# A change to a kernel

A Trainium2 kernel in raw Bass. Each change is traced through the code before it is run; then its result is given, and at the end why.

## The inputs

From the reference program:

~~~python
D_MODEL = 1024
BATCH = 1
SEQ = 256
DEPTH = 1
GRID_W = 64
CTX_LEN = 256
FNET_DIM = 512
FNET_GROUPS = 4
FNET_GROUP_DIM = FNET_DIM // FNET_GROUPS
HG_DIM = 512
HG_HEADS = 4
HG_HEAD_DIM = HG_DIM // HG_HEADS
HG_CHUNK = 16
D_FF = 2816
CONV_K = 3
N_MOD = 6
EPS = 1e-6
OFF_FNET = 0
OFF_Q = OFF_FNET + FNET_DIM
OFF_FF = OFF_Q + HG_DIM
OFF_FB = OFF_FF + HG_DIM
OFF_I = OFF_FB + HG_DIM
OFF_G = OFF_I + HG_DIM
OFF_GA = OFF_G + HG_DIM
OFF_GB = OFF_GA + D_MODEL
IN_DIM = OFF_GB + D_MODEL
N_MEM = 256
MIX_WIDTH = D_MODEL
POOL_WIDTH = MIX_WIDTH // 2
POOL_GROUPS = 4
POOL_GROUP_DIM = POOL_WIDTH // POOL_GROUPS
POOL_WINDOWS = (2, 4, 8, 16)
GLA_VALUE_WIDTH = MIX_WIDTH - POOL_WIDTH
GLA_KEY_WIDTH = GLA_VALUE_WIDTH // 2
GLA_HEADS = 4
GLA_DK = GLA_KEY_WIDTH // GLA_HEADS
GLA_DV = GLA_VALUE_WIDTH // GLA_HEADS
GLA_GATE_RANK = 16
GLA_GATE_NORMALIZER = 16.0
GLA_CHUNK = 64
OFF_Q_2 = POOL_WIDTH
OFF_K = OFF_Q_2 + GLA_KEY_WIDTH
OFF_V = OFF_K + GLA_KEY_WIDTH
def setup_inputs(seed=0):
    out = dict(first_inputs(seed))
    for name, value in second_inputs(seed + 1).items():
        if name != "x":
            out[name + "_2"] = value
    return out
def setup_inputs(seed=0):
    import zlib
    import numpy as np
    out = dict(_drawn_inputs(seed))
    spreads = {}
    factors = {'ctx': 3.802,
     'c_ctx': 3.253,
     'hg_lb': 8.0,
     'hg_onorm_g': 3.762,
     'ffn_conv_b': 7.614,
     'gk_b_2': 3.334,
     'gla_norm_w_2': 2.92,
     'norm_xattn_w_2': 8.0,
     'norm_mem_w_2': 6.968,
     'ffn_conv_b_2': 45.449,
     'norm_ffn_w_2': 8.0}
    for name, (base, spread) in spreads.items():
        noise = np.random.default_rng([zlib.crc32(name.encode()), seed]).standard_normal(out[name].shape)
        drawn = base * np.exp(spread * noise) if base else spread * noise
        out[name] = jnp.asarray(drawn.astype(out[name].dtype))
    for name, factor in factors.items():
        out[name] = (out[name] * factor).astype(out[name].dtype)
    return out
~~~

## The kernel

This version passes the check below. Parts that the changes do not touch are left out, as marked.

~~~python
import itertools
import numpy as np
import concourse.bass as bass
from concourse import mybir
from contextlib import ExitStack
F32 = mybir.dt.float32
F32R = mybir.dt.float32r
U8 = mybir.dt.uint8
ALU = mybir.AluOpType
ACT = mybir.ActivationFunctionType
AX = mybir.AxisListType.X
KT = 8
L = 256
NFF = 22
RAW = 4
HL = 4
MEM0 = 16512
EPS = 1e-6
# ... lines 19 to 28 left out
KTILES = {"wk": 8, "wv": 8, "w_in_t": 8, "w_in": 8, "w_a": 4, "w_b": 4, "w_out": 8, "up": 8, "down": 8, "w_in2": 8,
          "w_in2_t": 8, "w_out2": 8, "wq": 8, "wo": 8, "up2": 8, "down2": 8}
IN_Q, IN_FF, IN_G, IN_GA = 4, 8, 20, 24
DLAG = 3
GRING = 4
# ... lines 34 to 36 left out
CENTRE1, TAPS1 = 2, (1, 0)
SCAN = ["diag0", "diag1"] + [(v, s) for v in range(7) for s in range(2)] + ["far0", "far1"]
PAIRS = [(s, m, p) for s in range(2) for m in (8, 9) for p in range(2)] + ["last0", "last1"]
ATT = [("scores", 0)]
# ... lines 41 to 55 stand in the diff
    return [i - DLAG] if i >= DLAG else []
def chunk_list():
    out = []
    def one(name, n, k0=0, k1=None):
# ... lines 60 to 63 left out
    def ffn(up, down, beside=()):
        for i in range(NFF):
            one(up, i)
            one(up, i + NFF)
            for n in behind(down == "down2", i):
# ... lines 69 to 80 left out
    for kind, n in FILL:
# ... lines 82 to 116 left out
NCH = len(CHUNKS)
INDEX = {(name, n, k0): j for j, (name, n, k0, _) in enumerate(CHUNKS)}
def ch(name, n, k0=0):
    return INDEX[name, n, k0]
# ... lines 121 to 123 left out
    for j, (name, n, _, _) in enumerate(CHUNKS):
# ... lines 125 to 128 left out
        elif name in ("up", "down", "up2", "down2") or (name == "wk" and n in (4, 5)) or (name == "wv" and n < 2):
# ... lines 130 to 136 left out
        elif name in ("w_a", "w_b") or (name == "w_out" and n == 0):
# ... lines 138 to 147 left out
    def up(self, event):
        assert self.order[self.n] == event, (event, self.order[self.n])
        self.n += 1
        return self.sem
# ... lines 152 to 154 left out
    def up(self):
        self.n += 1
        return self.sem
# ... lines 158 to 160 left out
    def wait_ge(self, signal, event):
        if signal is None:
            return
        value = event if isinstance(signal, Steps) else signal.at[event]
        if self.passed.get(id(signal), 0) < value:
            self.e.wait_ge(signal.sem, value)
            self.passed[id(signal)] = value
class Ring:
    def __init__(self, n):
        self.until, self.n, self.slot = [(None, None)] * n, 0, {}
    def take(self, key, signal, event):
        assert key not in self.slot, key
        i = self.n % len(self.until)
        self.n += 1
        free, self.until[i] = self.until[i], (signal, event)
        self.slot[key] = i
        return i, free
# ... lines 178 to 180 left out
def program(nc, D):
    with ExitStack() as ctx:
        M = {}
        def put(name, kb, shape, dt=F32):
            M[name] = nc.alloc_sbuf_tensor_at(name, shape, dt, offset=MEM0 + int(kb * 1024))
# ... lines 186 to 216 left out
        Z = 94
# ... lines 218 to 279 left out
        put("q128", Z + 80.5, [128, 2, 128])
        put("V2", Z + 81.5, [128, 2, 512])
        put("rg", Z + 85.5, [128, 4, L])
        put("A2", Z + 89.5, [128, 2, 4, L])
# ... lines 284 to 289 stand in the diff
        banks = [psum[:, i, :] for i in range(8)]
        def signal(name, events=(0,), step=1):
            return Signal(ctx.enter_context(nc.semaphore(f"s_{name}")), events, step)
        def landed(name, events=(0,)):
            return signal(f"l_{name}", events, 16)
        class S:
            vec, conv, ident, msk, dft, mem = (landed(n) for n in ("vec", "conv", "ident", "msk", "dft", "mem"))
            poolw, gkw, invc = (landed(n) for n in ("poolw", "gkw", "invc"))
            crow = landed("crow", ("c", "ctx"))
            sc = [landed(f"sc{k}") for k in range(KT)]
            x = [landed(f"x{i}") for i in range(2)]
            ctx = [landed(f"ctx{i}") for i in range(2)]
# ... lines 302 to 310 stand in the diff
            state = signal("state", range(2))
            score = signal("score", SCAN)
# ... lines 313 to 319 stand in the diff
            hi = signal("hi", range(NCH))
            rowc = signal("rowc", ("crow", "cs", "cb", "arow0"))
            sqx = signal("sqx", range(8))
            lbe = signal("lbe")
            root = signal("root", NORMS)
            by_row = signal("by_row", ("x", "rsd", "w_out2", "wo"))
# ... lines 326 to 335 left out
            sqo = signal("sqo", ("h0", "h1", "g0", "g1"))
            fm = signal("fm", [("PP", g) for g in range(4)] + [("hi", g) for g in range(4)])
            ybh = signal("ybh", range(2))
            memx = signal("memx", [(v, k) for k in MEM_ORDER for v in ("sq", "scaled", "hi")])
            mh = signal("mh", range(8))
            sqr = signal("sqr", [(name, j) for name in RESIDUALS for j in range(8)])
            kT = signal("kT", range(8))
            half = signal("half", [(i, v) for i in range(NFF) for v in range(2)])
# ... lines 344 to 346 left out
            gh = signal("gh", FPAIRS)
            xh = signal("xh", [(name, j) for name in AHEAD for j in range(8)])
            expz = signal("expz", ("exp", "ln", "eG", "enG", "eD"))
            V2 = signal("V2", range(2))
# ... lines 351 to 356 stand in the diff
            oh = signal("oh", range(4))
            const = signal("const", ("ones", "cst", "fgm"))
            lb = signal("lb", ("less", "lb"))
            ada = signal("ada", list(range(8)) + list(range(16, 48)))
            both = signal("both")
            inv = signal("inv", NORMS)
# ... lines 363 to 376 left out
            fml = signal("fml", range(4))
            ga = signal("ga", range(8))
            ybl = signal("ybl", range(2))
            gb = signal("gb", range(8))
# ... lines 381 to 387 stand in the diff
            glu = signal("glu", FPAIRS)
            gl = signal("gl", FPAIRS)
            xl = signal("xl", [(name, j) for name in AHEAD for j in range(8)])
            raw2 = signal("raw2", [16, 4, 5, 6, 7, 0, 1, 2, 3, 12, 13, 14, 15])
# ... lines 392 to 400 left out
            qT = signal("qT", range(8))
            prob = signal("prob", [(v, h) for h in range(4) for v in ("max", "prob")])
            ol = signal("ol", range(4))
# ... lines 404 to 409 stand in the diff
            xr = signal("xr", range(KT))
            mask = signal("mask")
            summ = signal("summ", MEM_ORDER[1:])
            mnl = signal("mnl", MEM_ORDER)
            zero = signal("zero", ("ones", 0))
        own_dve = Steps(ctx.enter_context(nc.semaphore("s_own_dve")))
        vec, ident, ones, cst, xT = M["vec"], M["ident"], M["ones"], M["cst"], M["xT"]
        raw, whi, wlo = M["raw"], M["whi"], M["wlo"]
        lin_ring, aux_ring = Ring(4), Ring(4)
        def col(name, i=0, n=1):
            return vec[:, VOFF[name] + i:VOFF[name] + i + n]
        def lin_bank(key):
            return banks[lin_ring.slot[key]]
        def aux_bank(key):
            return banks[4 + aux_ring.slot[key]]
# ... lines 425 to 427 left out
        def lo(j):
            return (S.lo_dve if LOW_BY[j] == "dve" else S.lo_pool), j
# ... lines 430 to 433 left out
        def rc(key):
            a, b = RC[key]
            return M["rc"][:, a:b]
# ... lines 437 to 460 left out
        def down_at(f, j):
            return aux_bank(("down", f, j // 2))[:, (j % 2) * L:(j % 2) * L + L]
# ... lines 463 to 484 left out
        def sq_user(key, signal, event):
            sq_free[key] = sq_ring.take(key, signal, event)[1]
        def ht_user(key, signal, event):
            ht_free[key] = ht_ring.take(key, signal, event)[1]
        def mem_user(k):
            if k != MEM_ORDER[0]:
                sq_user(("memsq", k), S.summ, k)
            sq_user(("mem", k), S.mnl, k)
        for j in range(8):
            sq_user(("ff", j), S.fk, ("f", j))
        for h in range(4):
            sq_user(("q", h), S.qx, h)
        for n in range(2):
            sq_user(("heads", 0, n), S.total, f"h{n}")
        for k in (3, 4, 5, 6, 7):
            mem_user(k)
        for name in RESIDUALS:
            if name == "w_out2":
                for n in range(2):
                    sq_user(("heads", 1, n), S.total, f"g{n}")
# ... lines 505 to 513 stand in the diff
        for g in range(4):
            ht_user(("pooled", g), S.ctl, g)
        def sq_at(key):
            return M["sq"][:, sq_ring.slot[key], :]
        def ht_at(key):
            return M["ht"][:, ht_ring.slot[key], 0:L]
        def pe(e):
            w = Engine(e)
            def weights(c):
                return tuple(x[:, c % HL, :].rearrange("p (k n) -> p k n", k=8) for x in (whi, wlo))
            def lin(name, n, ps, x, free=(None, None), beside=None, late=False):
                c = ch(name, n)
                wh, wl = weights(c)
                xh, xl, high, high_event, low, low_event = x
                w.wait_ge(*free)
                w.wait_ge(S.hi, c)
                for k in range(KTILES[name]):
                    w.wait_ge(high, high_event(k))
                    e.matmul(ps, wh[:, k, :], xh(k), start=k == 0, stop=False)
                    if not late:
                        w.wait_ge(*lo(c))
# ... lines 535 to 539 left out
                if late:
                    w.wait_ge(*lo(c))
                    for k in range(KTILES[name]):
                        t = e.matmul(ps, wl[:, k, :], xh(k), start=False, stop=k == KTILES[name] - 1)
                t.then_inc(S.chunk.up(c))
            def lins(columns, x, lag):
                xh, xl, high, high_event, low, low_event = x
                cs = [ch(name, n) for name, n, _, _ in columns]
                for c, (_, _, _, free) in zip(cs, columns):
                    w.wait_ge(*free)
                    w.wait_ge(S.hi, c)
                for k in range(KT + lag):
# ... lines 552 to 558 left out
                    if k >= lag:
                        for c, (_, _, ps, _) in zip(cs, columns):
                            w.wait_ge(*lo(c))
                            t = e.matmul(ps, weights(c)[1][:, k - lag, :], xh(k - lag), start=False,
                                         stop=k - lag == KT - 1)
                            if k - lag == KT - 1:
                                t.then_inc(S.chunk.up(c))
            def lin_parts(columns, x, cut, between=None, one_bank=False):
                xh, xl, high, high_event, low, low_event = x
                for part in (range(cut), range(cut, KT)):
                    for name, n, ps, free in columns:
                        c = ch(name, n)
                        wh, wl = weights(c)
                        w.wait_ge(*free)
                        w.wait_ge(S.hi, c)
# ... lines 574 to 579 left out
                        w.wait_ge(*lo(c))
                        for k in part:
                            t = e.matmul(ps, wl[:, k, :], xh(k), start=False, stop=k == KT - 1, skip_group_check=one_bank)
                        if part[-1] == KT - 1:
                            t.then_inc(S.chunk.up(c))
                        elif between and name == columns[0][0] and n == columns[0][1]:
                            between()
            def lin_tok(name, n, outs, x, frees):
                xh, xl, high, high_event, low, low_event = x
                for half in range(2):
                    c = ch(name, 2 * n + half)
                    wh, wl = (v[:, c % HL, :].rearrange("p (k n) -> p k n", n=256) for v in (whi, wlo))
                    w.wait_ge(S.hi, c)
                    for m in range(2 * len(outs)):
# ... lines 594 to 597 left out
                        for k4 in range(4):
                            k = 4 * half + k4
                            w.wait_ge(high, high_event(k))
                            e.matmul(ps, xh(k)[:, sl], wh[:, k4, :], start=k == 0 and m % 2 == 0, stop=False,
                                     skip_group_check=True)
                            w.wait_ge(low, low_event(k))
                            e.matmul(ps, xl(k)[:, sl], wh[:, k4, :], start=False, stop=False, skip_group_check=True)
                        w.wait_ge(*lo(c))
                        for k4 in range(4):
                            k = 4 * half + k4
                            t = e.matmul(ps, xh(k)[:, sl], wl[:, k4, :], start=False, stop=k == KT - 1,
                                         skip_group_check=True)
                    t.then_inc(S.chunk.up(c))
            def lin_rows(name, chunks, last, outs, x, frees, ready):
                xh, xl, high, high_event, low, low_event = x
                for n in chunks:
                    c = ch(name, n)
                    wh, wl = (v[:, c % HL, :].rearrange("p (k n) -> p k n", n=512) for v in (whi, wlo))
# ... lines 616 to 642 left out
            def spread(key, bank):
                w.wait_ge(S.inv, key)
                for i in range(rc(key).shape[1]):
                    t = e.matmul(bank[:, i * 128:i * 128 + 128], rc(key)[:, i:i + 1].broadcast_to((128, 128)),
                                 ident[:, :], start=True, stop=True)
                t.then_inc(S.spread.up(key))
# ... lines 649 to 660 left out
            for h in range(2):
                slot, _ = lin_ring.take(("rows", h), *((S.arow1, 0) if h else (S.rowc, "arow0")))
                rows.append(banks[slot])
            for who, ring, first in ((0, lin_ring, 0), (1, aux_ring, 4)):
                w.wait_ge(S.const, "cst")
                w.wait_ge(S.rowc, "crow")
                for half in range(2):
                    slot, _ = ring.take(("row", who, half), S.ada, 7)
# ... lines 669 to 689 left out
            slot, _ = aux_ring.take("turned", S.mod, "amul")
# ... lines 691 to 859 left out
            def lin_wide(name, n, ps, free, beside=None):
                c = ch(name, n)
                wh, wl = weights(c)
                w.wait_ge(*free)
                w.wait_ge(S.hi, c)
                for k in range(KT):
                    w.wait_ge(S.xh, ("wo", k))
                    w.wait_ge(S.xl, ("wo", k))
# ... lines 868 to 871 left out
                w.wait_ge(*lo(c))
                for k in range(KT):
                    t = e.matmul(ps[:, 0:L], wl[:, k, :], M["h2"][:, k, 0, :], start=False, stop=k == KT - 1,
                                 skip_group_check=True)
                t.then_inc(S.chunk.up(c))
# ... lines 877 to 890 left out
            def slab(f, down, k):
                c = ch(down, k)
                wh, wl = weights(c)
                gh, gl = M["gh"][:, k % GRING, :], M["gl"][:, k % GRING, :]
                w.wait_ge(S.hi, c)
                w.wait_ge(S.gh, (f, k))
                for j in range(8):
                    if k == 0 and j % 2 == 0:
                        _, free = aux_ring.take(("down", f, j // 2), S.xnew, (down, j + 1))
                        w.wait_ge(*free)
                    ps = down_at(f, j)
                    e.matmul(ps, wh[:, j, :], gh, start=k == 0 and j % 2 == 0, stop=False, skip_group_check=True)
                    w.wait_ge(*lo(c))
                    e.matmul(ps, wl[:, j, :], gh, start=False, stop=False, skip_group_check=True)
                    w.wait_ge(S.gl, (f, k))
                    t = e.matmul(ps, wh[:, j, :], gl, start=False, stop=k == NFF - 1, skip_group_check=True)
                    if k == NFF - 1 and j in (1, 3, 5):
                        t.then_inc(S.summed.up((f, j)))
                t.then_inc(S.chunk.up(c))
            def slabs(f, down, ks):
                for k in ks:
                    w.wait_ge(S.hi, ch(down, k))
                    w.wait_ge(S.gh, (f, k))
                for j in range(8):
                    ps = down_at(f, j)
                    for k in ks:
                        c = ch(down, k)
                        wh, wl = weights(c)
                        gh, gl = M["gh"][:, k % GRING, :], M["gl"][:, k % GRING, :]
                        e.matmul(ps, wh[:, j, :], gh, start=False, stop=False, skip_group_check=True)
                        w.wait_ge(*lo(c))
                        e.matmul(ps, wl[:, j, :], gh, start=False, stop=False, skip_group_check=True)
                        w.wait_ge(S.gl, (f, k))
                        t = e.matmul(ps, wh[:, j, :], gl, start=False, stop=k == NFF - 1, skip_group_check=True)
                        if j == 7:
# ... lines 926 to 931 stand in the diff
                if i >= DLAG:
                    slab(0, "down", i - DLAG)
            slab(0, "down", NFF - 3)
            mem_key(4)
            slabs(0, "down", (NFF - 2, NFF - 1))
            mem_key(5)
            hm = ahead("down")
            for n in (16, 4, 5, 6):
                ring, first = (aux_ring, 4) if n in (16, 4) else (lin_ring, 0)
                slot, free = ring.take(("w_in2", n), S.raw2, n)
                lin("w_in2", n, banks[first + slot][:, 0:L], hm, free)
            means("down", M["ssum"][:, 0, :], 4, S.sums, ("down", 7), (S.by_row, "rsd"))
            slot, free = lin_ring.take(("w_in2", 7), S.raw2, 7)
            lin("w_in2", 7, banks[slot][:, 0:L], hm, free, lambda: spread("rsd", aux_bank("down")[:, L:2 * L]))
# ... lines 946 to 1063 left out
            residual("wo", of("oh", "ol", S.oh, lambda k: k // 2, S.ol, lambda k: k // 2), 2, 6, lambda: mix(3))
            order = [(lin_ring.n + i) % 4 for i in range(4)]
            gate_slots, gate_ring = order[:3], Ring(3)
            gate_ring.until = [lin_ring.until[s] for s in gate_slots]
            last_free = lin_ring.until[order[3]]
# ... lines 1069 to 1087 stand in the diff
            def splits(upto):
                for j in range(at[0], min(upto, NCH)):
                    name, n, k0, k1 = CHUNKS[j]
                    w.wait_ge(S.w[j % RAW], j)
                    if j >= HL:
                        w.wait_ge(S.chunk, j - HL)
                    e.activation(whi[:, j % HL, 0:(k1 - k0) * 128], raw[:, j % RAW, 0:(k1 - k0) * 128],
                                 ACT.Copy).then_inc(S.hi.up(j))
                    at[0] = j + 1
            def root(key, mean, eps=0):
                e.activation(rc(key), mean, ACT.Sqrt, bias=cst[:, eps:eps + 1]).then_inc(S.root.up(key))
            def by_row(key, out, bank):
                w.wait_ge(S.spread, key)
                e.activation(out, bank, ACT.Copy).then_inc(S.by_row.up(key))
            def sqrt_next():
                e.activation(cst[:, 2:3], cst[:, 1:2], ACT.Sqrt)
            def squares(name, j, src, gain=None):
                out = M["ssum"][:, 0, :]
                w.wait_ge(S.xnew, (name, j))
                if j:
                    w.wait_ge(*sq_free[name, j])
                    out = sq_at((name, j))
                t = e.activation(out[:, 0:L], src, ACT.Square)
                if gain is not None:
                    t = e.activation(out[:, L:2 * L], src, ACT.Square, scale=gain)
                t.then_inc(S.sqr.up((name, j)))
            def mem_step(k):
                memT, first = M["memT"], k == MEM_ORDER[0]
                w.wait_ge(S.mem, 0)
# ... lines 1117 to 1121 left out
                e.activation(out[:, 0:L], memT[:, k, :], ACT.Square).then_inc(S.memx.up(("sq", k)))
                w.wait_ge(*sq_free["mem", k])
                ht = sq_at(("mem", k))[:, 0:L]
                e.activation(ht, memT[:, k, :], ACT.Copy,
                             scale=col("norm_mem_w_2", k)).then_inc(S.memx.up(("scaled", k)))
                w.wait_ge(S.memx, ("scaled", k))
                e.activation(M["mnh"][:, k, :], ht, ACT.Copy).then_inc(S.memx.up(("hi", k)))
            def mem_key(j):
                splits(ch("wk", j) + HL)
                w.wait_ge(S.chunk, ch("wk", j))
                w.wait_ge(S.ada, 47)
                e.activation(M["kT"][:, j, :], lin_bank(("wk", j))[:, 0:L], ACT.Copy).then_inc(S.kT.up(j))
            def mem_value(n):
                splits(ch("wv", 2 * n) + HL)
                splits(ch("wv", 2 * n + 1) + HL)
                w.wait_ge(S.chunk, ch("wv", 2 * n + 1))
                w.wait_ge(S.inv, "mem")
                for m in range(2):
                    e.activation(M["vM"][:, m, n * 256:n * 256 + 256], lin_bank(("wv", n))[:, m * 256:m * 256 + 256],
                                 ACT.Copy, scale=rc("mem")[:, m:m + 1]).then_inc(S.vM.up((n, m)))
            cs, lbs, crow = M["cs"], M["lbs"], M["crow"]
            e.dma_start(crow[:, 0, :], D["c_row"]).then_inc(S.crow.up("c"), 16)
            e.dma_start(crow[:, 1, :], D["cc_row"]).then_inc(S.crow.up("ctx"), 16)
# ... lines 1145 to 1148 left out
            e.activation(cs[:, :, 1], col("c_ctx", 0, 8), ACT.Silu).then_inc(S.rowc.up("cs"))
            for i in range(8):
                w.wait_ge(S.x[i // 4], 0)
                w.wait_ge(S.ctx[i // 4], 0)
                e.activation(M["sqs"][:, i, :].rearrange("p (v t) -> p v t", v=2), M["xc"][:, :, i, :],
                             ACT.Square).then_inc(S.sqx.up(i))
                if i == 3:
                    w.wait_ge(S.rows, "cb")
                    e.activation(M["cb"][:, :], row_of(0), ACT.Copy).then_inc(S.rowc.up("cb"))
            w.wait_ge(S.const, "cst")
            sqrt_next()
            w.wait_ge(S.total, "x")
# ... lines 1161 to 1165 left out
            e.activation(M["arow"][:, 0:512], lin_bank(("rows", 0))[0:2, :], ACT.Copy).then_inc(S.rowc.up("arow0"))
            splits(2)
            for k in range(KT):
                w.wait_ge(S.scaled, k)
                e.activation(ht_bank(k)[:, L:2 * L], M["xr"][:, k, L:2 * L], ACT.Identity, scale=M["amul"][:, k, 1:2],
                             bias=M["mod"][:, k, 1:2]).then_inc(S.scaled_ctx.up(k))
                w.wait_ge(S.scaled_ctx, k)
                e.activation(M["hch"][:, k, :], ht_bank(k), ACT.Copy).then_inc(S.hch.up(k))
# ... lines 1174 to 1176 left out
            for j in range(8):
                c = ch("w_in", IN_FF + j)
                splits(c + HL)
                w.wait_ge(S.chunk, c)
                w.wait_ge(*sq_free["ff", j])
                e.activation(sq_at(("ff", j)), lin_bank(("ff", j))[:, :], ACT.Sigmoid).then_inc(S.sgf.up(j))
            for n in range(4, 8):
                splits(ch("w_in_t", n) + HL)
            for m in range(4):
                w.wait_ge(*((S.tokens, ("V", m)) if m < 3 else (S.chunk, ch("w_in_t", 7))))
                e.activation(M["V"][:, m, :], lin_bank(("V", m))[:, :], ACT.Copy).then_inc(S.V.up(m))
# ... lines 1188 to 1201 left out
            def near(v):
# ... lines 1203 to 1205 left out
                for odd in range(2):
                    out, src = (x.rearrange("p h (n a c) -> p (h n) a c", a=2, c=1 << v)[:, :, odd, :]
# ... lines 1208 to 1280 left out
            for k in range(KT):
                w.wait_ge(S.hn, k)
                e.activation(M["h2h"][:, k, :], ht_at(("hn", k)), ACT.Identity,
                             bias=M["mod"][:, 24 + k, 0:1]).then_inc(S.h2h.up(k))
# ... lines 1285 to 1288 left out
            def residual(name):
                if name != "down":
                    splits(ch(name, 0) + HL)
                for j in range(8):
# ... lines 1293 to 1297 left out
                    if name in AHEAD:
# ... lines 1299 to 1302 left out
                        e.activation(M["h2h"][:, j, :], xT[:, j, :], ACT.Copy,
                                     scale=gain_of(name)(j)).then_inc(S.xh.up((name, j)))
# ... lines 1305 to 1334 left out
            def ffn(f, up, down):
                w.wait_ge(S.conv, 0)
                for i in range(NFF):
# ... lines 1338 to 1353 left out
                    for half in range(2):
# ... lines 1355 to 1357 left out
                        e.activation(acc_at(t), z_at(f, t), ACT.Identity, scale=conv_weight(f, n, centred(f)),
                                     bias=conv_bias(f, n)).then_inc(S.acc0.up((f, t)))
# ... lines 1360 to 1381 left out
            e.activation(az[:, :], az[:, :], ACT.Exp, scale=-1.0).then_inc(S.expz.up("exp"))
            w.wait_ge(S.expz, "exp")
            e.activation(az[:, :], az[:, :], ACT.Ln, bias=cst[:, 1:2]).then_inc(S.expz.up("ln"))
# ... lines 1385 to 1387 left out
            e.activation(eG[:, :], M["cs2"][:, :], ACT.Exp, scale=1.0 / 16).then_inc(S.expz.up("eG"))
            e.activation(enG[:, :], M["cs2"][:, :], ACT.Exp, scale=-1.0 / 16).then_inc(S.expz.up("enG"))
            w.wait_ge(S.logg, "rest")
            e.activation(eD[:, :], M["lg"][:, :], ACT.Exp, scale=1.0 / 16).then_inc(S.expz.up("eD"))
# ... lines 1392 to 1395 left out
            w.wait_ge(S.inv, "rsd")
            for m in range(2):
                w.wait_ge(*((S.chunk, ch("w_in2_t", 3)) if m else (S.tokens, "V2")))
                e.activation(M["V2"][:, m, :], lin_bank(("V2", m))[:, :], ACT.Copy,
                             scale=rc("rsd")[:, m:m + 1]).then_inc(S.V2.up(m))
            for h in range(4):
                if h == 3:
                    for g in range(4):
                        w.wait_ge(S.pooled, g)
                        e.activation(M["cth"][:, g, :], ht_at(("pooled", g)), ACT.Copy).then_inc(S.cth.up(g))
# ... lines 1406 to 1411 left out
            for h in range(4):
                w.wait_ge(S.yb, (1, h))
                e.activation(M["cth"][:, 4 + h, :], M[("zb", "az")[h // 2]][:, (h % 2) * L:(h % 2) * L + L],
                             ACT.Copy).then_inc(S.cth.up(4 + h))
# ... lines 1416 to 1419 left out
            def turn(h):
# ... lines 1421 to 1423 left out
                e.activation(M["PT"][:, h % 2, :], aux_bank(("turned", h))[:, :], ACT.Copy).then_inc(S.PT.up(h))
            def mix(h):
                w.wait_ge(S.att, ("mix", h))
                e.activation(M["oh"][:, 2 * h:2 * h + 2, :].rearrange("p a b -> p (a b)"), lin_bank(("mix", h))[:, :],
                             ACT.Copy).then_inc(S.oh.up(h))
            for h in range(4):
                splits(ch("wq", 2 * h) + HL)
                if h == 0:
                    w.wait_ge(S.total, "w_out2")
# ... lines 1433 to 1446 left out
                for s in range(2):
                    t = e.activation(M["E"][:, h % 2, s * L:s * L + L], ps[:, s * L:s * L + L], ACT.Exp, scale=1.0 / 16,
                                     bias=M["sm"][:, 8 + 2 * h + s:9 + 2 * h + s],
                                     accum_out=M["sm"][:, 16 + 2 * h + s:17 + 2 * h + s])
# ... lines 1451 to 1453 left out
            mem_value(3)
            turn(3)
            mix(3)
# ... lines 1457 to 1472 stand in the diff
                return own_dve.up()
            def tt(out, a, b, op):
                return e.tensor_tensor(out, a, b, op)
            def stt(out, a, s, b, o1, o2):
                return e.scalar_tensor_tensor(out=out, in0=a, scalar=s, in1=b, op0=o1, op1=o2)
            at = [0]
            def los(upto):
                for j in range(at[0], min(upto, NCH)):
                    if LOW_BY[j] == "dve":
                        w.wait_ge(S.hi, j)
                        low_half(e, j).then_inc(S.lo_dve.up(j))
                    at[0] = j + 1
            def inverse(key):
                w.wait_ge(S.root, key)
                e.reciprocal(rc(key), rc(key)).then_inc(S.inv.up(key))
# ... lines 1488 to 1498 left out
            def add_squares(name, j, n=L):
                if j == 0:
                    return
                acc = M["ssum"][:, 0, 0:n]
                w.wait_ge(S.sqr, (name, j))
                if j > 1:
                    w.wait_ge(S.sums, (name, j - 1))
                tt(acc, acc, sq_at((name, j))[:, 0:n], ALU.add).then_inc(S.sums.up((name, j)))
            lbs = M["lbs"]
            e.memset(ones[:, 1:2], 1.0 / 128)
            e.memset(ones[:, 0:1], 1.0 / 1024).then_inc(S.const.up("ones"))
# ... lines 1510 to 1531 left out
            tt(turned, turned, col("ada_b", 8, 8).unsqueeze(2).broadcast_to(two), ALU.add).then_inc(own())
# ... lines 1533 to 1537 left out
            for k in range(KT + 2):
                if k < KT:
                    w.wait_ge(*ht_bank_free[k])
                    w.wait_ge(S.xr, k)
                    e.tensor_scalar(ht_bank(k)[:, 0:L], M["xr"][:, k, 0:L], amul[:, k, 0:1], mod[:, k, 0:1], ALU.mult,
                                    ALU.add).then_inc(S.scaled.up(k))
# ... lines 1544 to 1548 left out
            tt(lbs[:, 0:4], lbs[:, 4:8], lbs[:, 8:12], ALU.add).then_inc(own())
# ... lines 1550 to 1554 left out
            e.tensor_scalar(lbs[:, 16:20], lbs[:, 12:16], -1.0, 1.0, ALU.mult, ALU.add).then_inc(S.lb.up("lb"))
            f, kk, qx, Q2 = M["f"], M["kk"], M["qx"], M["Q2"]
            w.wait_ge(S.hcl, 7)
            for j in range(8):
# ... lines 1559 to 1561 left out
                e.tensor_scalar(f[:, :, d, h, :], sq_at(("ff", j)).rearrange("p (w t) -> p w t", w=2),
                                lbs[:, 16 + h:17 + h], lbs[:, 12 + h:13 + h], ALU.mult,
                                ALU.add).then_inc(S.fk.up(("f", j)))
                w.wait_ge(S.fk, ("f", j))
                e.tensor_scalar(kk[:, :, d, h, :], f[:, :, d, h, :], -1.0, 1.0, ALU.mult,
                                ALU.add).then_inc(S.fk.up(("k", j)))
# ... lines 1568 to 1716 left out
            rs = aux_bank("w_out")[:, 0:L]
# ... lines 1718 to 1743 left out
            def ffn(f, up):
                others = TAPS1 if f else TAPS2
                for i in range(NFF):
# ... lines 1747 to 1758 left out
                    for tap in others:
                        for n, t in tiles:
                            dst, src = shifted(f, acc_at(t), z_at(f, t), tap)
# ... lines 1762 to 1823 left out
            rsd, ps = M["rsd0"][:, :], aux_bank("down")
            los(ch("w_in2", 5) + HL)
            w.wait_ge(S.total, "down")
            e.tensor_copy(rc("rs1"), ps[:, 0:2]).then_inc(own())
# ... lines 1828 to 1928 left out
            def second_x():
                w.wait_ge(S.xl, ("down", 7))
                w.wait_ge(S.spread, "rs1")
# ... lines 1932 to 1940 left out
            for h in range(4):
                buf = (zb, az)[h // 2][:, (h % 2) * L:(h % 2) * L + L]
                w.wait_ge(S.on, (1, h))
                w.wait_ge(S.spread, f"g{h // 2}")
# ... lines 1945 to 1952 left out
            w.wait_ge(S.spread, "mem")
# ... lines 1954 to 1958 left out
            w.wait_ge(S.by_row, "w_out2")
# ... lines 1960 to 1963 left out
            for h in range(4):
                for n in (2 * h, 2 * h + 1):
                    los(ch("wq", n) + HL)
                    w.wait_ge(S.chunk, ch("wq", n))
                    tt(M["qT"][:, n, :], lin_bank(("wq", n))[:, 0:L], M["rsd1"][:, :], ALU.mult).then_inc(S.qT.up(n))
                mx, nm, su, inv = (M["sm"][:, 8 * i + 2 * h:8 * i + 2 * h + 2] for i in range(4))
# ... lines 1970 to 1978 left out
                e.reciprocal(inv, su).then_inc(own())
                w.wait_ge(own_dve, own_dve.n)
                for s in range(2):
                    t = e.tensor_scalar(E[:, s * L:s * L + L], E[:, s * L:s * L + L], inv[:, s:s + 1], None, ALU.mult)
# ... lines 1983 to 1986 left out
            los(ch("wv", 7) + HL)
            low_mix(3)
            residual("wo")
# ... lines 1990 to 2006 stand in the diff
            def los(upto):
                for j in range(at[0], min(upto, NCH)):
                    if LOW_BY[j] == "pool":
                        w.wait_ge(S.hi, j)
# ... lines 2011 to 2013 left out
            for i in range(1, 8):
# ... lines 2015 to 2017 left out
                e.tensor_tensor(ssx, ssx, M["sqs"][:, i, :], ALU.add).then_inc(S.ssx.up(i))
# ... lines 2019 to 2026 left out
            def mem_low(k):
                if k != MEM_ORDER[0]:
# ... lines 2029 to 2033 left out
                    e.tensor_tensor(acc, acc, sq_at(("memsq", k))[:, 0:L], ALU.add).then_inc(S.summ.up(k))
                w.wait_ge(S.memx, ("hi", k))
# ... lines 2036 to 2043 left out
            w.wait_ge(S.xnew, ("down", 7))
# ... lines 2045 to 2047 left out
            e.memset(M["rm"][:, :, :], 1.0).then_inc(S.zero.up("ones"))
            w.wait_ge(S.zero, "ones")
            e.memset(M["rm"][:, :, 0:1], 0.0).then_inc(S.zero.up(0))
            los(NCH)
        def sync(e):
            w = Engine(e)
            at = [0]
            def loads(upto):
                for j in range(at[0], min(upto, NCH)):
                    name, n, k0, k1 = CHUNKS[j]
                    if j >= RAW:
                        w.wait_ge(*lo(j - RAW))
                    e.dma_start(raw[:, j % RAW, 0:(k1 - k0) * 128],
                                D[name][n, :, k0 * 128:k1 * 128]).then_inc(S.w[j % RAW].up(j), 16)
                    at[0] = j + 1
            def ada(j):
                slot, buf = ada_at(j)
                e.dma_start(buf, D["adaT"][j, :, :]).then_inc(S.ada_in[slot].up(j), 16)
            def scale(k):
                e.dma_start(M["ada_sc"][:, k, :], D["ada"][k, :, :]).then_inc(S.sc[k].up(0), 16)
            def tokens(i):
                s = slice(4 * i, 4 * i + 4)
                e.dma_start(xT[:, s, :], D["xT"][:, s, :]).then_inc(S.x[i].up(0), 16)
                e.dma_start(M["ctxT"][:, s, :], D["ctxT"][:, s, :]).then_inc(S.ctx[i].up(0), 16)
            e.dma_start(vec[:, 0:NVEC1], D["vec"][:, 0:NVEC1]).then_inc(S.vec.up(0), 16)
            tokens(0)
            tokens(1)
            e.dma_start(ident[:, :], D["ident"]).then_inc(S.ident.up(0), 16)
# ... lines 2076 to 2086 left out
            e.dma_start(M["maskf"][:, :], D["mask"]).then_inc(S.msk.up(0), 16)
            e.dma_start(M["dft"][:, :], D["dft"]).then_inc(S.dft.up(0), 16)
            e.dma_start(vec[:, NVEC1:NVEC], D["vec"][:, NVEC1:NVEC]).then_inc(S.conv.up(0), 16)
# ... lines 2090 to 2104 left out
            for fill in BESIDE:
                for kind, n in fill:
                    loads(last_chunk(kind, n) + HL + RAW)
                ada_next()
            loads(ch(*LAST_IN) + HL + RAW)
            for _ in range(3):
                ada_next()
            w.wait_ge(S.heads, (0, 1))
            e.dma_start(M["memT"][:, :, :], D["memT"]).then_inc(S.mem.up(0), 16)
            for _ in range(5):
                ada_next()
            loads(ch("down", NFF - 1) + HL + RAW)
            w.wait_ge(S.xnew, ("down", 7))
            w.wait_ge(S.xh, ("down", 7))
# ... lines 2119 to 2128 stand in the diff
        def _(e):
            pe(e)
        @block.scalar
        def _(e):
            act(e)
        @block.vector
        def _(e):
            dve(e)
        @block.gpsimd
        def _(e):
            pool(e)
        @block.sync
        def _(e):
            sync(e)
def constants():
# ... lines 2144 to 2148 left out
    scale = 1.0 / np.sqrt(L * 128.0)
# ... lines 2150 to 2162 left out
def kernel(**inputs):
# ... lines 2164 to 2187 left out
    w_in2 = np.concatenate([w2[:, 0:1536], w2[:, 1552:2064], w2[:, 1536:1552],
                            np.zeros((1024, 112), np.float32)], axis=1)
    arrays = {
        "vec": np.ascontiguousarray(np.concatenate([columns(n, w) for n, w in VEC], axis=1)),
        "xT": tokens(x["x"]), "ctxT": tokens(x["ctx"]), "memT": tokens(x["mem_2"]),
        "pool_w": np.ascontiguousarray(x["pool_w_2"][0].transpose(1, 0, 2).reshape(128, 512)),
        "gk_w2": np.ascontiguousarray(x["gk_w2_2"][0]),
        "wk": blocks(x["xattn_wkv_2"][0][:, 0:1024]), "wv": blocks_t(x["xattn_wkv_2"][0][:, 1024:2048]),
        "ada": np.ascontiguousarray(x["ada_w"][0][:, 1024:2048].reshape(8, 128, 1024)),
        "c_row": np.ascontiguousarray(x["c"]), "cc_row": np.ascontiguousarray(x["c_ctx"].reshape(1, 1024)),
        "adaT": np.ascontiguousarray(x["ada_w"][0].T.reshape(48, 128, 1024)),
        "w_in_t": blocks_512(np.concatenate([x["w_in"][0][:, 0:512], x["w_in"][0][:, 2048:2560]], axis=1)),
        "w_in2_t": blocks_512(w2[:, 1024:1536]), "w_in": blocks(x["w_in"][0]),
        "w_a": blocks(x["w_a"][0]), "w_b": blocks(x["w_b"][0]), "w_out": blocks(x["w_out"][0]),
# ... lines 2202 to 2214 stand in the diff
~~~

## The check

Each version is built for the chip and then run in the instruction-level simulator with its race detector on. The run must end, and the outputs must be finite and agree with the reference within bounds. A version can fail by a data race, a semaphore race, a deadlock, NaN or inf, wrong values, a read of memory that it has not written, or a refusal by the build. The simulator fills memory that was never written with NaN and refuses most reads of bytes that still belong to an earlier tile.

## Change 1, to the kernel above

~~~diff
--- before.py
+++ after.py
@@ -41,15 +41,15 @@
 for _h in range(1, 4):
     ATT += [("turned", _h - 1), ("scores", _h), ("mix", _h - 1)]
 ATT += [("turned", 3), ("mix", 3)]
-RESIDUALS = ("w_out", "down", "w_out2", "wo", "down2")
+RESIDUALS = ("w_out", "down", "w_out2", "wo")
 AHEAD = ("down", "w_out2", "wo")
 FTILES = [(f, t) for f in range(2) for t in range(2 * NFF)]
 FPAIRS = [(f, i) for f in range(2) for i in range(NFF)]
 ADA_OF = [[j] + ([j + 6] if j < 2 else []) for j in range(6)] + [list(range(16 + j, 48, 3)) for j in range(3)]
 NVEC1 = VOFF["ffn_conv_b"]
-NORMS = ("x", "h0", "h1", "w_out", "mem", "rsd", "rs1", "g0", "g1", "w_out2", "wo", "down2")
+NORMS = ("x", "h0", "h1", "w_out", "mem", "rsd", "rs1", "g0", "g1", "w_out2", "wo", "y0", "y1")
 RC = {"x": (0, 4), "h0": (4, 8), "h1": (8, 12), "w_out": (12, 14), "mem": (14, 16), "rsd": (16, 18), "rs1": (18, 20),
-      "g0": (20, 24), "g1": (24, 28), "w_out2": (28, 30), "wo": (30, 32), "down2": (32, 34)}
+      "g0": (20, 24), "g1": (24, 28), "w_out2": (28, 30), "wo": (30, 32), "y0": (32, 33), "y1": (33, 34)}
 def behind(f, i):
     if f and i >= NFF - 2:
         return [NFF - 2 - DLAG, NFF - 1 - DLAG] if i == NFF - 1 else []
@@ -284,6 +284,10 @@
         put("oh", Z + 16, [128, 8, L], F32R)
         put("ol", Z + 24, [128, 8, L], F32R)
         put("qT", Z + 32, [128, 8, L])
+        put("fw", Z + 52, [128, 1024])
+        put("yt", 12, [128, 4, 512])
+        put("ysq", Z + 56, [128, 512])
+        put("ysum", 11.984375, [128, 4])
         put("E", Z + 40, [128, 2, 512])
         put("PT", Z + 44, [128, 2, 512])
         psum = ctx.enter_context(nc.psum_tensor("bank", [128, 8, 512], F32))
@@ -302,9 +306,10 @@
             ada_in = [landed(f"ada{s}", ADA_OF[s]) for s in range(9)]
             w = [landed(f"w{s}", range(s, NCH, RAW)) for s in range(RAW)]
             out = landed("out", range(4))
+            fw = landed("fw")
             chunk = signal("chunk", range(NCH))
-            summed = signal("summed", [(f, j) for f in range(2) for j in (1, 3, 5)])
-            total = signal("total", ("x", "h0", "h1", "w_out", "mem", "down", "g0", "g1", "w_out2", "wo", "down2"))
+            summed = signal("summed", [(0, j) for j in (1, 3, 5)] + [(1, b) for b in range(3)])
+            total = signal("total", ("x", "h0", "h1", "w_out", "mem", "down", "g0", "g1", "w_out2", "wo"))
             rows = signal("rows", ("cb", "cbx", "rows", "turned"))
             tokens = signal("tokens", [("V", m) for m in range(3)] + ["fnet", "V2"])
             keyT = signal("keyT", range(4))
@@ -313,7 +318,7 @@
             heads = signal("heads", [(f, n) for f in range(2) for n in range(2)])
             dft_mm = signal("dft_mm", [("tok", g) for g in range(4)] + [("dim", g) for g in range(4)])
             gate_low = signal("gate_low")
-            spread = signal("spread", ("x", "h0", "h1", "w_out", "rsd", "rs1", "g0", "g1", "mem", "w_out2", "wo", "down2"))
+            spread = signal("spread", ("x", "h0", "h1", "w_out", "rsd", "rs1", "g0", "g1", "mem", "w_out2", "wo"))
             pair = signal("pair", PAIRS)
             mixed = signal("mixed", range(4))
             att = signal("att", ATT)
@@ -351,6 +356,7 @@
             cth = signal("cth", range(8))
             rgs = signal("rgs", range(4))
             xg = signal("xg", range(8))
+            ysq = signal("ysq", range(4))
             vM = signal("vM", [(n, m) for n in range(4) for m in range(2)])
             soft = signal("soft", range(4))
             PT = signal("PT", range(4))
@@ -381,7 +387,7 @@
             merged = signal("merged", range(8))
             ml = signal("ml", range(8))
             xnew = signal("xnew", [(name, j) for name in RESIDUALS for j in range(8)])
-            sums = signal("sums", [(name, j) for name in RESIDUALS for j in range(1, 8) if name != "down2" or j < 6])
+            sums = signal("sums", [(name, j) for name in RESIDUALS for j in range(1, 8)])
             hn = signal("hn", range(8))
             h2l = signal("h2l", range(8))
             taps = signal("taps", FTILES)
@@ -404,6 +410,7 @@
             value = signal("value", range(NFF))
             z2 = signal("z2", range(NFF))
             y = signal("y", range(4))
+            ys = signal("ys", range(2))
             lo_dve = signal("lo_dve", [j for j in range(NCH) if LOW_BY[j] == "dve"])
             lo_pool = signal("lo_pool", [j for j in range(NCH) if LOW_BY[j] == "pool"])
             ssx = signal("ssx", range(1, 8))
@@ -505,9 +512,7 @@
             for j in range(8):
                 if name == "w_out" and j < 3:
                     mem_user(j)
-                if name == "down2" and j > 5:
-                    sq_user((name, j), S.total, name)
-                elif j:
+                if j:
                     sq_user((name, j), S.sums, (name, j))
         for k in range(8):
             ht_user(("hn", k), S.h2l, k)
@@ -926,6 +931,35 @@
                             t.then_inc(S.chunk.up(c))
                     if j in (1, 3, 5):
                         t.then_inc(S.summed.up((f, j)))
+            def y_at(b):
+                return aux_bank(("down", 1, b))
+            def slab_rows(ks):
+                for k in ks:
+                    w.wait_ge(S.hi, ch("down2", k))
+                    w.wait_ge(S.gh, (1, k))
+                for b in range(4):
+                    m, half = b // 2, b % 2
+                    tile, cols = slice(m * 128, m * 128 + 128), slice(half * 512, half * 512 + 512)
+                    if ks[0] == 0:
+                        _, free = aux_ring.take(("down", 1, b), S.y, b)
+                        w.wait_ge(*free)
+                        w.wait_ge(S.xnew, ("wo", 7))
+                        for j in range(4):
+                            e.matmul(y_at(b)[:, j * 128:j * 128 + 128], xT[:, 4 * half + j, tile], ident[:, :],
+                                     start=j == 0, stop=False, is_transpose=True, skip_group_check=True)
+                    for k in ks:
+                        c = ch("down2", k)
+                        wh, wl = whi[:, c % HL, cols], wlo[:, c % HL, cols]
+                        gh, gl = M["gh"][:, k % GRING, tile], M["gl"][:, k % GRING, tile]
+                        e.matmul(y_at(b), gh, wh, start=False, stop=False, skip_group_check=True)
+                        w.wait_ge(S.gl, (1, k))
+                        e.matmul(y_at(b), gl, wh, start=False, stop=False, skip_group_check=True)
+                        w.wait_ge(*lo(c))
+                        t = e.matmul(y_at(b), gh, wl, start=False, stop=k == NFF - 1, skip_group_check=True)
+                        if b == 3:
+                            t.then_inc(S.chunk.up(c))
+                    if ks[-1] == NFF - 1 and b < 3:
+                        t.then_inc(S.summed.up((1, b)))
             x = of("h2h", "h2l", S.h2h, lambda k: k, S.h2l, lambda k: k)
             for i in range(NFF):
                 up_pair(0, "up", i, x)
@@ -1069,19 +1103,9 @@
             for i in range(NFF):
                 second_pair(i, gate_ring, banks[order[3]])
                 for n in behind(1, i):
-                    slab(1, "down2", n)
-            slab(1, "down2", NFF - 3)
-            slabs(1, "down2", (NFF - 2, NFF - 1))
-            slot, free = aux_ring.take("down2", S.y, 3)
-            w.wait_ge(*free)
-            parts = [(M["ssum"][:, 0, :], S.sums, 5)] + [(sq_at(("down2", j)), S.sqr, j) for j in (6, 7)]
-            for src, signal, j in parts:
-                w.wait_ge(signal, ("down2", j))
-                for i in range(2):
-                    t = e.matmul(banks[4 + slot][:, i:i + 1], src[:, i * 128:i * 128 + 128], ones[:, 0:1],
-                                 start=j == 5 and i == 0, stop=j == 7, skip_group_check=True)
-            t.then_inc(S.total.up("down2"))
-            spread("down2", aux_bank("down2"))
+                    slab_rows((n,))
+            slab_rows((NFF - 3,))
+            slab_rows((NFF - 2, NFF - 1))
         def act(e):
             w = Engine(e)
             at = [0]
@@ -1457,16 +1481,18 @@
             residual("wo")
             ffn(1, "up2", "down2")
             splits(NCH)
-            def gained(j):
-                e.activation(M["xg"][:, j, :], xT[:, j, :], ACT.Copy, scale=col("norm_final_w_2", j)).then_inc(S.xg.up(j))
             sqrt_next()
-            for j in range(8):
-                squares("down2", j, xT[:, j, :])
-            gained(0)
-            w.wait_ge(S.total, "down2")
-            root("down2", aux_bank("down2")[:, 0:2])
-            for j in range(1, 8):
-                gained(j)
+            for b in range(4):
+                w.wait_ge(*((S.summed, (1, b)) if b < 3 else (S.chunk, ch("down2", NFF - 1))))
+                if b:
+                    w.wait_ge(S.ysq, b - 1)
+                e.activation(M["ysq"][:, :], aux_bank(("down", 1, b))[:, :], ACT.Square,
+                             accum_out=M["ysum"][:, b:b + 1]).then_inc(S.ysq.up(b))
+                if b % 2:
+                    w.wait_ge(S.ysq, b)
+                    w.wait_ge(S.ys, b // 2)
+                    e.activation(rc(f"y{b // 2}"), M["ysum"][:, b:b + 1], ACT.Sqrt, scale=1.0 / 1024,
+                                 bias=M["ysum"][:, b - 1:b]).then_inc(S.root.up(f"y{b // 2}"))
         def dve(e):
             w = Engine(e)
             def own():
@@ -1990,17 +2016,18 @@
             inverse("wo")
             w.wait_ge(S.by_row, "wo")
             ffn(1, "up2")
-            for j in range(8):
-                w.wait_ge(*((S.summed, (1, j | 1)) if j < 6 else (S.chunk, ch("down2", NFF - 1))))
-                tt(xT[:, j, :], down_at(1, j), xT[:, j, :], ALU.add).then_inc(S.xnew.up(("down2", j)))
-                if 0 < j < 7:
-                    add_squares("down2", j - 1)
-            inverse("down2")
-            w.wait_ge(S.spread, "down2")
-            rs = aux_bank("down2")[:, 0:L].unsqueeze(1).broadcast_to((128, 2, L))
-            for n in range(4):
-                w.wait_ge(S.xg, 2 * n + 1)
-                tt(xT[:, 2 * n:2 * n + 2, :], M["xg"][:, 2 * n:2 * n + 2, :], rs, ALU.mult).then_inc(S.y.up(n))
+            for m in range(2):
+                part = M["ysum"][:, 2 * m:2 * m + 1]
+                w.wait_ge(S.ysq, 2 * m)
+                e.tensor_scalar(part, part, 1.0 / 1024, EPS, ALU.mult, ALU.add).then_inc(S.ys.up(m))
+                inverse(f"y{m}")
+                w.wait_ge(S.inv, f"y{m}")
+                w.wait_ge(S.fw, 0)
+                w.wait_ge(S.summed, (1, 2))
+                w.wait_ge(S.ysq, 2 * m + 1)
+                for b in (2 * m, 2 * m + 1):
+                    stt(M["yt"][:, b, :], aux_bank(("down", 1, b))[:, :], rc(f"y{m}"),
+                        M["fw"][:, (b % 2) * 512:(b % 2) * 512 + 512], ALU.mult, ALU.mult).then_inc(S.y.up(b))
         def pool(e):
             w = Engine(e)
             at = [0]
@@ -2119,10 +2146,14 @@
             e.dma_start(M["poolw"][:, :], D["pool_w"]).then_inc(S.poolw.up(0), 16)
             e.dma_start(M["gkw"][:, :], D["gk_w2"]).then_inc(S.gkw.up(0), 16)
             e.dma_start(M["invc"][:, :], D["invc"]).then_inc(S.invc.up(0), 16)
+            loads(ch("up2", 1) + RAW)
+            w.wait_ge(S.xnew, ("wo", 7))
+            e.dma_start(M["fw"][:, :], D["final_row"]).then_inc(S.fw.up(0), 16)
             loads(NCH)
-            for n in range(4):
-                w.wait_ge(S.y, n)
-                e.dma_start(D["out"][:, 2 * n:2 * n + 2, :], xT[:, 2 * n:2 * n + 2, :]).then_inc(S.out.up(n), 16)
+            for b in range(4):
+                w.wait_ge(S.y, b)
+                e.dma_start(D["out"][b // 2, :, (b % 2) * 512:(b % 2) * 512 + 512],
+                            M["yt"][:, b, :]).then_inc(S.out.up(b), 16)
             w.wait_ge(S.out, 3)
         block = ctx.enter_context(nc.Block())
         @block.tensor
@@ -2202,13 +2233,14 @@
         "up": blocks(x["ffn_up"][0]), "down": np.ascontiguousarray(x["ffn_down"][0].reshape(NFF, 128, 1024)), "w_in2": blocks(w_in2),
         "w_out2": blocks(x["w_out_2"][0]), "wq": blocks(x["xattn_wq_2"][0]), "wo": blocks(x["xattn_wo_2"][0]),
         "up2": blocks(x["ffn_w_up_2"][0]), "down2": np.ascontiguousarray(x["ffn_w_down_2"][0].reshape(NFF, 128, 1024)),
+        "final_row": np.ascontiguousarray(np.broadcast_to(x["norm_final_w_2"].reshape(1, 1024), (128, 1024))),
         **constants(),
     }
     nc = bacc.Bacc("TRN2", target_bir_lowering=False, num_devices=1)
     D = {n: nc.dram_tensor(f"in_{n}", a.shape, mybir.dt.from_np(a.dtype), kind="ExternalInput").ap()
          for n, a in arrays.items()}
-    D["out"] = nc.dram_tensor("out_y", (128, 8, L), F32, kind="ExternalOutput").ap()
+    D["out"] = nc.dram_tensor("out_y", (2, 128, 1024), F32, kind="ExternalOutput").ap()
     program(nc, D)
     r = run_bass_kernel_spmd(nc, [{f"in_{n}": a for n, a in arrays.items()}], core_ids=[0])
     y = r.results[0]["out_y"]
-    return np.ascontiguousarray(y.transpose(2, 1, 0).reshape(1, L, 1024))
+    return np.ascontiguousarray(y.reshape(1, L, 1024))
~~~

### Trace

1. The hunks, in order.
 - `RESIDUALS` drops "down2". `NORMS` and `RC` replace it with y0 (column 32) and y1 (column 33).
 - New SBUF: `fw` at Z+52 (4 KiB), `yt` at 12 (8 KiB), `ysq` at Z+56 (2 KiB), `ysum` at 11.984375 (16 bytes).
 - Semaphores: `fw`, `ysq` and `ys` are new; `summed` gets (1,0..2); `total`, `spread` and `sums` lose down2.
 - The `sq` ring loses the down2 users.
 - PE gains `y_at` and `slab_rows`; the down2 calls change and the final mean and spread go.
 - ACT: the squares and gains become four Square passes with `accum_out` and two Sqrt passes.
 - DVE: the residual add and final scale become `ys`, inverse and four `stt`.
 - Sync: a `fw` load, and four token-major output DMAs.
 - Host: `final_row`, output shape (2, 128, 1024), plain reshape.

2. Event lists. Is any event raised out of its list's order? `summed` is (0,1),(0,3),(0,5),(1,0),(1,1),(1,2). The first three still come from `slabs(0, ...)`, and the last three from `slab_rows` with `ks[-1] == NFF - 1 and b < 3`. Root goes wo, y0, y1, as in `NORMS`. `sums` now covers j 1..7 for the four remaining residuals, and the old down2 waits (`sums` 5, `sqr` 6 and 7, `total`, `spread`) disappear with their increments. `S.xg` keeps its declaration; its printed users go. The order closes.

3. The `sq` ring. The removed users came last in `RESIDUALS`, so no earlier slot number or free condition moves.

4. Trips of `slab_rows`. `behind(1, i)` gives 0 at i=3, 7 at i=10, nothing at i=20, and 17, 18 at i=21. Then 19 and the pair (20, 21) follow. Every k from 0 to 21 occurs once. `t.then_inc(S.chunk.up(c))` is reached at b=3 only, for k=20 before k=21. `chunk` therefore rises in chunk order and only after all four banks have read that weight slot and that `gh` slot. PE matmuls complete in program order, so releasing either slot there is sound.

5. Shapes and arithmetic. For b=1: m=0, tile 0:128, cols 512:1024. `gh` is 128 ff rows by 128 tokens and `wh` is 128 ff rows by 512 outputs, so the result is 128 tokens by 512 fp32, exactly one bank. The host stores down2 as (22, 128, 1024), so ff is on partitions and output columns are contiguous, the same data that the old `wh[:, j, :]` cut into eight. The products gh·wh, gl·wh and gh·wl match the old three. Stop falls at k=21 only.

6. Seeding the bank by transpose. Do the four transposes erase each other, or does the following matmul overwrite them? The first has start=True and clears the bank's bits. The next three address columns 128, 256 and 384 with clear bits and overwrite there. According to the Trainium skill's PSUM page, the transpose that clears the bits and never accumulates is the 1- or 2-byte one; an fp32 transpose sets the bits on its outputs. The inputs are `xT`, added to and loaded as fp32, and `ident`, also used against fp32 `rc` in `spread`. The bits of all 512 columns are then set, and the k=0 matmul with start=False adds. Data is stationary and identity moving, giving in.T: tokens on partitions, features 512*half + 128*j. This is the residual the old `tt(xT, down_at, xT)` added.

7. Is `xT` final when transposed? `w.wait_ge(S.xnew, ("wo", 7))` stands before the reads, and the add for j=7 is last in event order on DVE. The old later writers of `xT` (down2 sum and final scaling) are gone. The bank itself is waited for through `w.wait_ge(*free)`. Nothing printed takes the aux ring afterwards, so the four slots are distinct and stay held.

8. ACT tail. b=0 waits for `summed` (1,0), and b=3 for the last chunk. `ysq` is rewritten after waiting for `S.ysq, b - 1`, so write after write is ordered. At b=0 PE may be writing bank 1, a different bank. The Square gives a [128,1] sum for half a token row. At b=1 ACT waits for its own `ysq` 1 and for `ys` 0, then forms sqrt(ysum1/1024 + bias), where the bias is ysum0/1024 + EPS. That is the mean square over 1024 features plus EPS, added once.

9. DVE tail. Could ACT and DVE wait on each other? DVE m=0 waits for `ysq` 0, raises `ys` 0, then waits for root y0, which ACT issues after `ysq` 1. DVE next waits for `summed` (1,2), from PE alone, and `ysq` 1, already raised. ACT at b=3 needs `ys` 1; DVE raises it after its m=0 outputs and `ysq` 2, both available without root y1. No cycle. The in-place tensor_scalar on column 2m runs after ACT wrote it; ACT's concurrent accumulation is in the next column. `inverse` waits for root, and the `stt` reads wait for `inv`.

10. Banks under the `stt`. For m=0 DVE reads aux banks 0 and 1 after `ysq` 1, while ACT reads bank 2 or 3 and PE may write bank 3. For m=1, `ysq` 3 follows ACT's wait for the last chunk, so PE is finished as well. One tensor input is PSUM, the other is `fw` in SBUF, the scalar is [128,1], and the output is fp32 SBUF. These are legal operands.

11. Sync. `loads(ch("up2", 1) + RAW)` reaches three chunks past up2 1, since RAW is 4, and `one(up, i)` and `one(up, i + NFF)` are adjacent. With C = ch(up2, 0), the last load needs lo(C+1), which needs hi(C+1) and chunk C-3, still before up2. Then `S.xnew, ("wo", 7)` needs only chunks already loaded. No wait closes a loop, and `loads(NCH)` continues from the same counter. `fw` is waited for before DVE reads it.

12. Placement. `yt` is written after `summed` (1,2), so PE may still be reading weights and `gh` for b=3. Does 12..20 KiB overlap them, and does Z+52..58 overlap a live FFN buffer? The placements that decide are left out. What is printed nearby (E to Z+44, PT to Z+48, qT to Z+40) stops below Z+52. `ysum` ends exactly at 12 KiB: 11.984375*1024 = 12272, plus 16 is 12288. The `fw` load comes after xnew wo 7. No printed line shows a clash; the question stays open.

13. Output. `D["out"][b // 2, :, ...]` puts token 128m+p at row p, and each DMA waits for `S.y, b`. The end waits for `S.out, 3`, value 64, reached only by all four DMAs. The reshape gives (1, 256, 1024). `final_row` repeats the gain over 128 partitions, and `(b % 2) * 512` picks the right half.

14. Weighing. Ordering, bank use, values and deadlock all close in the printed lines. The riskiest new access is the accumulation onto the transposed `xT`, closed by the clearing `start=j == 0` and by fp32 transposes setting the bits. The residual risk is the unseen overlap of `yt`, `fw` and `ysq`. The forecast is a pass.

Verdict before the run: it passes the check (chance of passing: 76 in 100).

### Result

The version was refused by the build.

~~~text
AssertionError: SBUF tensor ysum_154 offset=28784 not aligned to 32
  line 2243, in kernel: program(nc, D)
  line 290, in program: put("ysum", 11.984375, [128, 4])
  line 185, in put: M[name] = nc.alloc_sbuf_tensor_at(name, shape, dt, offset=MEM0 + int(kb * 1024))
~~~

## Trying a fix

The build stops at `ysum`, the [128, 4] tensor that the change puts at 11.984375 KiB. `put` adds `int(kb * 1024)` = 12272 to `MEM0` = 16512, which gives the message's 28784; 28784 is 899 * 32 + 16, so it is off the required 32-byte boundary. The change's other three placements stand at whole KiB, and 16512 is 516 * 32, so they are aligned. The repair must supply 16 aligned bytes per partition that are free in the tail. Moving down to 11.96875 would claim bytes whose owner, if any, stands in left-out lines. `ssum` row 0 is safer: the passing version squared "down2" into it after the second FFN, and the change removed that use. Its first four columns can carry the four sums.

~~~diff
--- before.py
+++ after.py
@@ -288,5 +288,4 @@
         put("yt", 12, [128, 4, 512])
         put("ysq", Z + 56, [128, 512])
-        put("ysum", 11.984375, [128, 4])
         put("E", Z + 40, [128, 2, 512])
         put("PT", Z + 44, [128, 2, 512])
@@ -423,4 +422,5 @@
         vec, ident, ones, cst, xT = M["vec"], M["ident"], M["ones"], M["cst"], M["xT"]
         raw, whi, wlo = M["raw"], M["whi"], M["wlo"]
+        M["ysum"] = M["ssum"][:, 0, 0:4]
         lin_ring, aux_ring = Ring(4), Ring(4)
         def col(name, i=0, n=1):
~~~

No misaligned allocation is left and no space is added. `M["ysum"]` becomes a view that every use can slice. The last earlier readers of `ssum` row 0 are the PE means for "wo", which precede `summed` (1, 0) in PE order, and ACT waits for that event before its first sum. The main risk is a fault hidden by the refusal: `fw`, `yt` or `ysq` over a live buffer, or the fp32 transpose that seeds each bank. Chance of passing: 70 in 100.

The patched version passed the check.

The run confirms that the patched version builds and passes; it was not run on a chip. The fault is cured: `ysum` is now a view and has no base of its own. The patch takes back only the separate `ysum` allocation and adds no wait, so `ssum` row 0 is shared. That the means for "wo" read that row last rests on left-out lines, a guess which the forecast does not mark.

## Why change 1 failed

`alloc_sbuf_tensor_at` asserts that a tensor's full base address is a multiple of 32. The rule comes from the message; the element-size alignment that the Trainium skill's SBUF page asks of an operand is met by this address for fp32. Before the change there was no `ysum`: the tail summed its squares in `ssum` and `sq`, tensors already allocated. The build refuses the failing version, so no program exists and nothing reaches a chip.

The trace in hindsight. Step 12 went wrong. It worked out "11.984375*1024 = 12272, plus 16 is 12288", found that `ysum` ends where `yt` begins, and closed with "No printed line shows a clash". It tested overlap alone and never added `MEM0` or asked whether the allocator accepts any byte offset. The odd constant was itself a sign: the change's other offsets are whole KiB, and the nearby `Z + 80.5` is a multiple of 512 bytes. Step 14 then carried only overlap as the residual risk of placement.

Steps 8 and 9, which order the sums between ACT and DVE, hold on a recount. The trace named no second fault, only an open question of overlap for `yt`, `fw` and `ysq`; the patched version keeps those three placements and passes.

To carry over. When a change places an SBUF tensor at a hand-written offset, add the base and divide the full byte address by the allocator's alignment, 32 here, especially where a fractional offset squeezes a small tensor in front of another one.
